# A change to a kernel

A Trainium2 kernel in raw Bass. Each change is traced through the code before it is run; then its result is given, and at the end why.

## The inputs

From the reference program:

~~~python
D_MODEL = 2048
BATCH = 1
SEQ = 512
DEPTH = 2
DEC_BATCH = 8
DEC_SEQ = 4
PAST_LEN = 2048
PAGE_SIZE = 128
WINDOW = 128
ATT_HEAD_DIM = 64
ATT_Q_HEADS = D_MODEL // ATT_HEAD_DIM
ATT_KV_HEADS = 8
ATT_GROUP = ATT_Q_HEADS // ATT_KV_HEADS
ATT_INNER = ATT_Q_HEADS * ATT_HEAD_DIM
ATT_KV_WIDTH = ATT_KV_HEADS * ATT_HEAD_DIM
ATT_BLOCK = WINDOW
ATT_IN_COLS = ATT_INNER + 2 * ATT_KV_WIDTH + ATT_INNER
M_HEADS = 8
M_DV = D_MODEL // M_HEADS
M_DK = M_DV // 2
M_QK_WIDTH = M_HEADS * M_DK
M_INNER = M_HEADS * M_DV
M_CHUNK = 64
M_IN_COLS = 2 * M_QK_WIDTH + 3 * M_INNER + 2 * M_HEADS
N_ATT_LAYERS = (DEPTH + 1) // 2
N_MLSTM_LAYERS = DEPTH // 2
NORM_EPS = 1e-6
kernel_name = "hybrid_swa_sink_mlstm_sandwich_adaln_step"
_drawn_inputs = setup_inputs
def setup_inputs(seed: int = 0) -> dict:
    key = jax.random.key(seed)
    ks = jax.random.split(key, 24)
    f32 = jnp.float32
    w_buf = min(WINDOW, PAST_LEN)
    nrm = lambda k, shape, s=1.0: (jax.random.normal(k, shape, f32) * s).astype(f32)
    b_if_i = nrm(ks[18], (N_MLSTM_LAYERS, M_HEADS), 0.1)
    b_if_f = jnp.broadcast_to(jnp.linspace(3.0, 6.0, M_HEADS, dtype=f32), (N_MLSTM_LAYERS, M_HEADS)) \
        + nrm(ks[19], (N_MLSTM_LAYERS, M_HEADS), 0.1)
    return {
        "x_prompt": nrm(ks[0], (BATCH, SEQ, D_MODEL)),
        "x_sample": nrm(ks[1], (DEC_BATCH, DEC_SEQ, D_MODEL)),
        "c_prompt": nrm(ks[2], (BATCH, D_MODEL)),
        "c_sample": nrm(ks[3], (DEC_BATCH, D_MODEL)),
        "cache_k": nrm(ks[4], (N_ATT_LAYERS, DEC_BATCH, w_buf, ATT_KV_HEADS, ATT_HEAD_DIM)),
        "cache_v": nrm(ks[5], (N_ATT_LAYERS, DEC_BATCH, w_buf, ATT_KV_HEADS, ATT_HEAD_DIM)),
        "state_C": nrm(ks[6], (N_MLSTM_LAYERS, DEC_BATCH, M_HEADS, M_DK, M_DV)),
        "state_n": nrm(ks[7], (N_MLSTM_LAYERS, DEC_BATCH, M_HEADS, M_DK)),
        "state_m": nrm(ks[8], (N_MLSTM_LAYERS, DEC_BATCH, M_HEADS)),
        "w_ada": nrm(ks[9], (DEPTH, D_MODEL, 3 * D_MODEL), 0.5 * D_MODEL ** -0.5),
        "b_ada": nrm(ks[10], (DEPTH, 3 * D_MODEL), 0.02),
        "g_pre": 1.0 + nrm(ks[11], (DEPTH, D_MODEL), 0.02),
        "g_post": 1.0 + nrm(ks[12], (DEPTH, D_MODEL), 0.02),
        "w_in_attn": nrm(ks[13], (N_ATT_LAYERS, D_MODEL, ATT_IN_COLS), D_MODEL ** -0.5),
        "sinks": nrm(ks[14], (N_ATT_LAYERS, ATT_Q_HEADS), 0.5),
        "w_out_attn": nrm(ks[15], (N_ATT_LAYERS, ATT_INNER, D_MODEL), ATT_INNER ** -0.5),
        "w_in_mlstm": nrm(ks[16], (N_MLSTM_LAYERS, D_MODEL, M_IN_COLS), D_MODEL ** -0.5),
        "b_if_mlstm": jnp.concatenate([b_if_i, b_if_f], axis=-1),
        "g_head_mlstm": 1.0 + nrm(ks[20], (N_MLSTM_LAYERS, M_HEADS, M_DV), 0.02),
        "w_out_mlstm": nrm(ks[17], (N_MLSTM_LAYERS, M_INNER, D_MODEL), M_INNER ** -0.5),
    }
def setup_inputs(seed=0):
    import zlib
    import numpy as np
    out = dict(_drawn_inputs(seed))
    spreads = {}
    factors = {'g_post': 5.008, 'g_head_mlstm': 8.0}
    for name, (base, spread) in spreads.items():
        noise = np.random.default_rng([zlib.crc32(name.encode()), seed]).standard_normal(out[name].shape)
        drawn = base * np.exp(spread * noise) if base else spread * noise
        out[name] = __import__('jax').numpy.asarray(drawn.astype(out[name].dtype))
    for name, factor in factors.items():
        out[name] = (out[name] * factor).astype(out[name].dtype)
    return out
~~~

## The kernel

This version passes the check below. Parts that the changes do not touch are left out, as marked.

~~~python
from contextlib import ExitStack
import numpy as np
import concourse.bass as bass
from concourse import mybir
F32 = mybir.dt.float32
F32R = mybir.dt.float32r
ALU = mybir.AluOpType
ACT = mybir.ActivationFunctionType
AX = mybir.AxisListType.X
ds = bass.ds
P = 128
D = 2048
KT = D // P
TP = 512
NB, ND = 8, 4
TS = NB * ND
T = TP + TS
# ... lines 18 to 20 left out
QH, KVH, HD = 32, 8, 64
GR = 4
MH, DK, DV = 8, 128, 256
NC_ = TP // P
# ... lines 25 to 32 stand in the diff
    return {ph: sum(n * sum(size(k) for k in ks) for p, n, ks in PHASES[:i])
            for i, (ph, _, _) in enumerate(PHASES)}
UNITS = dict.fromkeys("ZOQKVYG", 1) | {"A": 8}
# ... lines 36 to 39 left out
FREED0 = {w: first_of(PHASES, lambda k, w=w: int(OWNER[k] == w)) for w in "ad"}
RAW0 = UNIT0["l0"]
SEGS = dict(out0=[(0, 4, (0, 2 * D, 8)), (4, 8, (1, 0, 12)), (12, 2, None)],
            out1=[(0, 4, (1, 2 * D, 20)), (4, 10, None)])
# ... lines 44 to 49 stand in the diff
C_NEGD, C_NEGS = 305, 305 + 768
# ... lines 51 to 86 left out
def offsets(sizes, at=0):
# ... lines 88 to 94 left out
XW = offsets([("x", KT * T), ("sq", 2 * T), ("r", T), ("vec", P)])
# ... lines 96 to 103 left out
def val(base, per, it, k=0):
    r, c = it
    n = base + c * per + k
    return n if r is None else r * per + n
# ... lines 108 to 111 left out
        self.eng, self.sem, self.base, self.k, self.it, self.per = eng, sem, 0, 0, (None, 0), 0
# ... lines 113 to 117 left out
        self.base, self.k, self.it, self.per = self.base + self.k, 0, (reg, 0), per
    def leave(self, iters):
        assert self.k == self.per, f"a loop body has {self.k} steps, not {self.per}"
        self.base, self.k, self.it, self.per = self.base + iters * self.per, 0, (None, 0), 0
def trunk(nc, x_prompt, x_sample, c_prompt, c_sample, cache_k, cache_v, state_C, state_n, state_m,
# ... lines 123 to 125 left out
    with ExitStack() as ctx:
# ... lines 127 to 133 left out
        raw = [sb(f"raw{i}", [P, D]) for i in range(2)]
# ... lines 135 to 140 left out
        fix = sb("fix", [P, C_FIX])
# ... lines 142 to 147 left out
        MX = ctx.enter_context(nc.psum_tensor("MX", [P, 4, 512], F32))
# ... lines 149 to 151 left out
        ident = fix[:, C_ID:C_ID + P]
        ones = fix[:, C_ONE:C_ONE + P]
        xw = area(XW, "x").rearrange("p (k t) -> p k t", k=KT)
# ... lines 155 to 185 left out
        GP = slice(64, 64 + MH)
        BP = slice(96, 96 + MH)
        R = rows[GP, :].rearrange("p (j t) -> p j t", j=3)
        RB = rows[BP, :].rearrange("p (j t) -> p j t", j=3)
        S = area(A1, "S").rearrange("p (c e) -> p c e", c=4)
# ... lines 191 to 198 left out
        Uc, wc = area(A1, "Uc"), area(A1, "wc")
        wb = area(A1, "wb").rearrange("p (h b) -> p h b", h=MH)
        nsT = area(A1, "nsT").rearrange("p (b h) -> p b h", b=NB)
        nout = area(A1, "nout")
        cm, sm, bm = area(A1, "cm"), area(A1, "sm"), area(A1, "bm")
        LI = area(A1, "h")[GP, 0:T]
        LF = area(A1, "h")[GP, T:2 * T]
        Ub = area(A1, "qa")[GP, :]
        Wr = area(A1, "qn")[GP, :]
        Bc = area(A1, "emt")[GP, :]
        Mr = area(A1, "S")[GP, 0:T]
        tg = area(A1, "D")[GP, 0:16]
        m0s = area(A1, "D")[GP, 16:24]
        bif = area(A1, "D")[GP, 24:26]
        nrow = area(A1, "wk")[0:64, 0:P]
        const_in, mask_in = sem("const_in"), sem("mask_in")
# ... lines 215 to 223 left out
        freed = {"a": sem("freed_a"), "d": sem("freed_d")}
# ... lines 225 to 238 left out
        x_ready = sem("x_ready")
# ... lines 240 to 246 left out
        dch, ach = sem("dch"), sem("ach")
        pads = sem("pads")
# ... lines 249 to 255 left out
        sc_ready, pmax_ready, pexp_ready, pn_ready = (sem("sc_ready"), sem("pmax_ready"),
                                                      sem("pexp_ready"), sem("pn_ready"))
        tr_ready, pt_done, pv_ready = sem("tr_ready"), sem("pt_done"), sem("pv_ready")
        om_done = sem("om_done")
        gl_in, gate_done = sem("gl_in"), sem("gate_done")
        gate_d, gate_a = sem("gate_d"), sem("gate_a")
        gate_ps, gate_v, gate_cols = sem("gate_ps"), sem("gate_v"), sem("gate_cols")
# ... lines 263 to 276 left out
        fin_ready, fin_a, fin_d = sem("fin_ready"), sem("fin_a"), sem("fin_d")
        out_done = sem("out_done")
        y_out = [sem("y_out0"), sem("y_out1")]
        def freed_at(ph, it, e):
            names = [p for p, _, _ in PHASES]
            while e < 0:
                r, c = it
                if r is None and c == 0:
                    ph = names[names.index(ph) - 1]
                    it = (None, ITERS[ph] - 1)
                else:
                    it = (r, c - 1)
                e += len(KINDS[ph])
            w = OWNER[KINDS[ph][e]]
            per = sum(OWNER[k] == w for k in KINDS[ph])
            upto = sum(OWNER[k] == w for k in KINDS[ph][:e + 1])
            return freed[w], val(FREED0[w][ph], per, it, upto)
        def unit_no(ph, it, e, j=0):
# ... lines 295 to 298 left out
        def slot_of(ph, e, j=0):
# ... lines 300 to 302 left out
        def landed_at(ph, it, e, j=0):
            ks = KINDS[ph]
            per = sum(UNITS[k] for k in ks)
            at = UNIT0[ph] + sum(UNITS[k] for k in ks[:e]) + j - RAW0
# ... lines 307 to 311 left out
        def two(ap):
# ... lines 313 to 318 stand in the diff
            k = 2 * (u % 8)
# ... lines 320 to 327 left out
        def _(sp):
# ... lines 329 to 348 left out
            def layer0(it):
                r, c = it
                g = c if r is None else r + c
                nz = nq = 0
                for e, kind in enumerate(L0K):
                    if kind == "Z":
                        col = g * 512 + (3072 + 128 * nz)
                        nz += 1
                    elif kind == "Q":
                        col = g * 512 + 128 * nq
                        nq += 1
                    elif kind == "K":
                        col = g * 128 + 2048
                    else:
                        col = g * 128 + 2560
                    load("l0", it, e, 0, win0[:, :, ds(col, P)])
# ... lines 365 to 396 left out
            def layer1(it):
                r, c = it
                h = c if r is None else r + c
                seen = dict.fromkeys("ZOQKV", 0)
                start = dict(Q=0, K=1024, V=2048, O=4096, Z=6144)
                for e, kind in enumerate(L1K):
                    width = P if kind in "QK" else DV
                    load("l1", it, e, 0, win1[:, :, ds(h * width + (start[kind] + P * seen[kind]), P)])
                    seen[kind] += 1
# ... lines 406 to 411 left out
        def _(pool):
# ... lines 413 to 503 left out
            def states(it, more):
# ... lines 505 to 510 left out
                new, at = fixed(pool, val(0, NB, it, NB)), fixed(pool, h)
# ... lines 512 to 526 left out
            pool.wait_ge(cs_out, 16 * MH)
            pool.wait_ge(Sp_out, 16 + 16 * MH)
            pool.wait_ge(head_done, 1 + MH)
            bias(20)
            for a in range(21, 24):
# ... lines 532 to 545 stand in the diff
            def ada_products(ph, it, e, mid=None):
                pair = pair_of(ph, e)
                for j in range(8):
                    s = j // 2 % 2
                    pe.wait_ge(lo_done, unit_no(ph, it, e, j) + 1)
                    for k in range(2):
                        lhsT = cT[:, (2 * j + k) * 18:(2 * j + k) * 18 + P]
                        at = SW * (j % 2) + k * 512
# ... lines 554 to 568 left out
            def entry(ph, it, e, points={}, h_base=None):
                s, pair = slot_of(ph, e), pair_of(ph, e)
                se, v = freed_at(ph, it, e - 2)
# ... lines 572 to 617 left out
            it0 = (None, 0)
            for e in range(8):
# ... lines 620 to 631 left out
                ada_products("ada0", it0, e, between)
# ... lines 633 to 639 stand in the diff
                    tr(MX[:, 0, P * c:P * c + P], vT[:, P * c:P * c + P], ident)
                tr(MX[:, 1, 0:P], kT[:, P + 384:P + 512], ident)
                tr(MX[0:TS, 1, P:2 * P], vT[:, TP:T], ident)
                tr(MX[0:TS, 1, 2 * P:3 * P], kT[:, P + TP:P + T], ident).then_inc(tv_ready, 1)
# ... lines 644 to 682 left out
            def scores(m, x):
# ... lines 684 to 689 stand in the diff
                              kk[hs, P * b:P * b + 2 * P], start=True, stop=True)
                last.then_inc(sc_ready, 1)
            def p_turn(m, x):
# ... lines 693 to 695 left out
                last.then_inc(tr_ready, 1)
# ... lines 697 to 711 left out
            def attend(m, p):
                if p == 0:
                    kv_turn(m)
                if p in (2, 5):
                    if p == 5:
                        sample_pv(m, 0)
                    sample_scores(m, p // 3)
                if p in (4, 8):
                    sample_turn(m, p // 8)
                if p == 9:
# ... lines 722 to 744 stand in the diff
                pe.wait_ge(ct_ready, 1)
                pe.wait_ge(u_lo_done, at)
# ... lines 747 to 762 left out
            def out_product(ph, h_base, n):
                def one(k, seg, r, i):
                    pe.wait_ge(freed["a"], r * 2 + (FREED0["a"][ph] + k - 1))
                    pe.wait_ge(lo_done, r * 2 + (UNIT0[ph] + k + 1))
                    points = {}
                    if seg and seg[2]:
# ... lines 769 to 772 left out
                                strip(r * (2 * STRIPS) + (first + j), j)
# ... lines 774 to 779 stand in the diff
                for k in range(KT - 2, KT):
# ... lines 781 to 784 left out
                last.then_inc(sums_ready, 1)
# ... lines 786 to 801 stand in the diff
                            tr(MX[:, bank, P * c:P * c + P], src[:, P * c:P * c + P], ident)
                    for j, src in enumerate((k1, v1[:, 0, :], v1[:, 1, :])):
# ... lines 804 to 860 left out
                if p == 8:
                    pe.wait_ge(cnew_done, val(0, NB, m, NB))
# ... lines 863 to 865 left out
                    for f in range(2):
                        for blk in range(2):
# ... lines 868 to 897 stand in the diff
            chain = Chain(act, ach)
            fn = act.activation
            it0 = (None, 0)
            act.dma_start(c_rows[0:1, :], c_prompt).then_inc(c_in, 16)
            act.dma_start(c_rows[1:NSEQ, :], c_sample).then_inc(c_in, 16)
            act.dma_start(fix[:, :], const[:, 0:C_FIX]).then_inc(const_in, 16)
# ... lines 904 to 911 left out
            def round_hi(ph, it, e, j=0):
                if ph == "ada0":
                    u = 8 * e + j
                    act.wait_ge(a0_in[u // 2 % 4], 16 * (u // 8 + 1))
                    if u >= 4:
                        act.wait_ge(w_used, u - 3)
                    fn(half_unit(w_hi, u), half_raw(u), ACT.Copy).then_inc(hi_done, 1)
                    return
                s = slot_of(ph, e, j)
                act.wait_ge(w_in[s], landed_at(ph, it, e, j))
                act.wait_ge(w_used, unit_no(ph, it, e, j - 1))
                if ph == "gate":
                    fn(w_hi[s][:, :].rearrange("p (k a n) -> p k a n", k=KT, n=32)[:, :, 0:2, 0:8],
                       raw[s][:, 0:KT * 16].rearrange("p (k a n) -> p k a n", k=KT, n=8),
                       ACT.Copy).then_inc(hi_done, 1)
                    return
                fn(w_hi[s][:, :], raw[s][:, :], ACT.Copy).then_inc(hi_done, 1)
# ... lines 929 to 1012 left out
            def empty0(it, m, e, nq, nz):
# ... lines 1014 to 1020 left out
                if kind == "Q":
# ... lines 1022 to 1027 left out
                    fn(qS[:, TS * nq:TS * nq + TS], PJ[:, 2 * pair + 1, TP - HT:HT], ACT.Copy,
                       scale=sc).then_inc(freed["a"], 1)
                if kind == "K":
                    if m is not None:
                        act.wait_ge(sc_ready, val(0, 16, m, 16))
                    chain(fn(two(kT[:, P:]), pj(pair), ACT.Copy))
                    chain(fn(two(kS[0:64, P:]), pj(pair, slice(64, 128)), ACT.Copy))
# ... lines 1035 to 1040 stand in the diff
                    if e:
# ... lines 1042 to 1061 stand in the diff
            def out_product(ph):
                def empty(k, used, blk):
# ... lines 1064 to 1068 left out
                    fn(obuf[:, ds(blk, 1), :].rearrange("p o (a t) -> p (o a) t", a=2), pj(pair),
                       ACT.Copy).then_inc(freed["a"], 1)
# ... lines 1071 to 1075 left out
                for seg in SEGS[ph]:
                    for r, i, k in blocks_of(act, ph, seg):
                        if not seg[2]:
                            ahead(k, r)
                        else:
# ... lines 1081 to 1089 left out
                            fn(misc[32:50, 0:512], MX[0:18, 2, :], ACT.Copy).then_inc(mod_copied, 1)
# ... lines 1091 to 1097 left out
            root(2)
# ... lines 1099 to 1116 stand in the diff
                if p == 0:
                    act.wait_ge(tr1_ready, val(0, 1, m, 1))
                    for j in range(2):
                        fn(vt1[:, :, P * j:P * j + P], MX[:, 1 + j, :].rearrange("p (c e) -> p c e", c=4),
                           ACT.Copy).then_inc(vt_done, 1)
                    fn(vs, MX[0:TS, 3, P:3 * P], ACT.Copy).then_inc(vt_done, 1)
# ... lines 1123 to 1148 left out
            def empty1(it, m, e, seen):
                kind, pair = L1K[e], pair_of("l1", e)
                act.wait_ge(w_used, ended("l1", it, e))
                r, c = it
                h = c if r is None else r + c
                if kind == "Z":
                    fn(obuf[:, ds(h * 2 + seen, 1), :].rearrange("p o (a t) -> p (o a) t", a=2), pj(pair),
                       ACT.Tanh, scale=0.5).then_inc(th_done, 1)
                if kind == "O":
                    fn(two(misc[:, :]), pj(pair), ACT.Tanh, scale=0.5).then_inc(th_done, 1)
                if kind in "QKV":
                    if m is not None:
                        if kind == "V":
                            act.wait_ge(ss1_ready, val(0, 1, m, 1))
                        else:
                            act.wait_ge(hout_done, val(0, 1, m, 1))
# ... lines 1165 to 1200 stand in the diff
            tt, ts, stt, cp = dve.tensor_tensor, dve.tensor_scalar, dve.scalar_tensor_tensor, dve.tensor_copy
            it0 = (None, 0)
            chain(dve.memset(cT[:, :].bitcast(mybir.dt.uint32), 0))
            dve.memset(st[:, :], 0.0).then_inc(om_done, 1)
            dve.drain().then_inc(head_done, 1)
            dve.drain().then_inc(mod_taken, 1)
# ... lines 1207 to 1238 left out
            def inv_rms(n):
                if n % 2:
                    dve.wait_ge(sq_used, KT * n)
                else:
                    dve.wait_ge(sums_ready, n // 2)
                ts(two(rB), MX[:, 0:2, 0:HT], 1.0 / D, EPS, ALU.mult, ALU.add).then_inc(ms_ready, 1)
                dve.wait_ge(rt_ready, n)
                chain(dve.reciprocal(rB, rB))
# ... lines 1247 to 1301 left out
            dve.wait_ge(spilled, 16)
# ... lines 1303 to 1313 stand in the diff
                chain(stt(SPs[:, 0:1024], negs[:, 0:1024], slope, MX[:, 0:2, :].rearrange("p a t -> p (a t)"),
# ... lines 1315 to 1318 left out
                tt(st[:, 3:4], st[:, 1:2], nsk, ALU.subtract).then_inc(smax_ready, 1)
# ... lines 1320 to 1324 left out
            def gate_sample(m, half):
                r, c = m
                g = c if r is None else r + c
                dve.wait_ge(pvs_ready, val(0, 2, m, half + 1))
                hs = slice(64 * half, 64 * half + 64)
                ob = obuf[hs, ds(g * 4, 4), TP:T]
                tt(ob, ob, MX[hs, 3, 0:P].rearrange("p (k t) -> p k t", k=4), ALU.mult).then_inc(om_done, 1)
            def soft(m, x):
                r, c = m
                g = c if r is None else r + c
# ... lines 1335 to 1340 stand in the diff
                          ALU.mult, ALU.add))
# ... lines 1342 to 1344 left out
                tt(st[:, o + 4:o + 6], st[:, o + 2:o + 4], nsk, ALU.subtract).then_inc(pmax_ready, 1)
# ... lines 1346 to 1361 left out
            def attend(m, p):
                if p == 0:
                    dve.wait_ge(ck_ready, val(0, 1, m, 1))
                    for j in range(2):
                        cols = slice(512 * j, 512 * j + 512)
# ... lines 1367 to 1378 stand in the diff
                if 11 <= p < 27:
                    norm(m, p - 11)
                if 13 <= p < 27:
                    gate_prompt(m, p - 13)
                if p == 27:
                    gate_prompt(m, 14)
                    gate_prompt(m, 15)
            def empty_z(ph, it, e, blk, nth):
# ... lines 1387 to 1392 stand in the diff
                nz = 0
                for e in range(len(L0K) + 1):
                    if e:
# ... lines 1396 to 1415 stand in the diff
            split_out(1)
            def out_product(ph):
                base = KT if ph == "out0" else 3 * KT
                dve.memset(rB, 0.0).then_inc(acc_done, 1)
                def ahead(k, r):
                    s = slot_of(ph, k + 1)
                    dve.wait_ge(hi_done, r * 2 + (UNIT0[ph] + k + 2))
                    tt(w_lo[s][:, :], raw[s][:, :], w_hi[s][:, :].bitcast(F32), ALU.subtract).then_inc(lo_done, 1)
                def add(k, r):
# ... lines 1425 to 1446 left out
                if ph == "out0":
# ... lines 1448 to 1457 stand in the diff
                chain(tt(ys, ys, rB[:, TP:T].unsqueeze(1).broadcast_to([P, KT, TS]), ALU.mult))
# ... lines 1459 to 1477 left out
            out_product("out0")
# ... lines 1479 to 1536 stand in the diff
                if p == 0:
                    ts(rows[BP, :], rows[GP, :], fix[GP, ds(h + (C_ID + 64), 1)], None, ALU.mult).then_inc(rb_done, 1)
# ... lines 1539 to 1608 left out
            def empty1(it, e, seen):
# ... lines 1610 to 1616 stand in the diff
                    dve.wait_ge(th_done, val(4 * GR, 4, it, order))
# ... lines 1618 to 1624 stand in the diff
                        empty1(it, e - 1, seen[L1K[e - 1]])
# ... lines 1626 to 1644 stand in the diff
            split_out(3)
            dve.wait_ge(cs_out, 16 * MH)
# ... lines 1647 to 1659 stand in the diff
_OUTS = [(1, TP, D), (NB, ND, D), (1, 1, WIN, KVH, HD), (1, 1, WIN, KVH, HD), (1, NB, WIN, KVH, HD),
# ... lines 1661 to 1677 left out
~~~

## The check

Each version is built for the chip and then run in the instruction-level simulator with its race detector on. The run must end, and the outputs must be finite and agree with the reference within bounds. A version can fail by a data race, a semaphore race, a deadlock, NaN or inf, wrong values, a read of memory that it has not written, or a refusal by the build. The simulator fills memory that was never written with NaN and refuses most reads of bytes that still belong to an earlier tile.

## Change 1, to the kernel above

~~~diff
--- before.py
+++ after.py
@@ -25,8 +25,8 @@
 EPS = 1e-6
 BIG = -1e30
 OWNER = dict(A="d", Z="d", O="d", Q="a", K="a", V="a", Y="a", G="a")
-L0K = "ZZZZQVQQQK"
-L1K = "ZOZOQKVV"
+L0K = "VQQQQKZZZZ"
+L1K = "QKVVZOZO"
 PHASES = [("ada0", 1, "A" * 8), ("l0", GR, L0K), ("out0", 1, "Y" * KT), ("gate", 1, "G"),
           ("l1", MH, L1K), ("out1", 1, "Y" * KT)]
 def first_of(kinds, size):
@@ -44,6 +44,7 @@
 SQ_PARTS = [range(0, 5), range(5, 10), range(10, KT)]
 STRIPS = 8
 RING = 4
+PIECES = [(kg, t) for kg in range(4) for t in range(5)]
 SW = 2 * 512
 C_ID, C_ONE, C_SLP, C_SLS, C_SEL = 0, 128, 256, 288, 296
 C_FIX = 305
@@ -313,6 +314,12 @@
             return ap.rearrange("p (a t) -> p a t", a=2)
         def per_seq(ap):
             return ap.unsqueeze(3).broadcast_to([P, ap.shape[1], NB, ND])
+        def attend_points(e, i):
+            p = 3 * (e - L0K.index("Z")) + i
+            return (0, p) if p >= 0 else (1, 3 * (len(L0K) - L0K.index("Z") + e) + i)
+        def memory_points(e, i):
+            p = 2 * (e - L1K.index("Z")) + i
+            return (0, p) if p >= 0 else (1, 2 * (len(L1K) - L1K.index("Z") + e) + i)
         def half_unit(w, u):
             return w[u // 2 % 2][:, SW * (u % 2):SW * (u % 2) + SW].rearrange("p (k n) -> p k n", k=2)
         def half_raw(u):
@@ -532,14 +539,14 @@
                 bias(a)
             pool.wait_ge(u_used, RING + 16 * STRIPS)
             pool.dma_start(xflat, x_spill).then_inc(reloaded, 16)
-            for t in range(5):
-                pool.wait_ge(fin_a, 2 * (t + 1))
-                pool.wait_ge(fin_d, 2 * (t + 1))
-                dst = y_prompt[0, P * t:P * t + P, :] if t < 4 else y_sample.rearrange("b t d -> (b t) d")
-                n = P if t < 4 else TS
-                pool.dma_start(dst, raw[t % 2][0:n, :]).then_inc(y_out[t % 2], 16)
-            pool.wait_ge(y_out[0], 48)
-            pool.wait_ge(y_out[1], 32)
+            for n, (kg, t) in enumerate(PIECES):
+                pool.wait_ge(fin_a, n + 1)
+                rows_, cols = (P if t < 4 else TS), slice(512 * kg, 512 * kg + 512)
+                dst = y_prompt[0, P * t:P * t + P, cols] if t < 4 else y_sample.rearrange("b t d -> (b t) d")[:, cols]
+                pool.dma_start(dst, raw[n // 4 % 2][0:rows_, 512 * (n % 4):512 * (n % 4) + 512])\
+                    .then_inc(y_out[n // 4 % 2], 16)
+            pool.wait_ge(y_out[0], 16 * 12)
+            pool.wait_ge(y_out[1], 16 * 8)
         @block.tensor
         def _(pe):
             mm, tr = pe.matmul, pe.transpose
@@ -633,7 +640,7 @@
             sums(0, SQ_PARTS[2])
             ada_turn("ada0", it0, 7, 7)
             def kv_turn(m):
-                se, v = freed_at("l0", m, len(L0K) - 1)
+                se, v = freed_at("l0", m, L0K.index("K"))
                 pe.wait_ge(se, v)
                 pe.wait_ge(om_done, val(1, 18, m))
                 for c in range(4):
@@ -684,6 +691,8 @@
                 j, bp, half = step(x)
                 hs = slice(64 * half, 64 * half + 64)
                 kk = kT if j // 2 == half else kS
+                if x >= 2:
+                    pe.wait_ge(pmax_ready, val(0, 16, m, x - 1))
                 for bl in range(2):
                     b = 2 * bp + bl
                     last = mm(MX[:, half, 256 * bl:256 * bl + 256], q0[hs, j, P * b:P * b + P],
@@ -722,23 +731,26 @@
                     sample_pv(m, 1)
                 if 0 <= p - 13 < 15:
                     pv(m, p - 13)
+                if 0 <= p - 10 < 16:
+                    scores(m, p - 10)
                 if 0 <= p - 12 < 16:
                     p_turn(m, p - 12)
-                if 0 <= p - 10 < 16:
-                    scores(m, p - 10)
                 if p == 27:
                     pv(m, 15)
             POINTS = (4, 10, KT - 1)
-            def layer0(it, m, h_base=None):
+            def layer0(it, prev, h_base=None):
                 for e in range(len(L0K)):
                     points = {}
-                    if m is not None:
-                        points = {k: (lambda p=3 * e + i: attend(m, p)) for i, k in enumerate(POINTS)}
+                    for i, k in enumerate(POINTS):
+                        age, p = attend_points(e, i)
+                        m = (it, prev)[age]
+                        if m is not None:
+                            points[k] = lambda m=m, p=p: attend(m, p)
                     entry("l0", it, e, points, h_base if e == 0 else None)
             layer0((None, 0), None, 0)
             with pe.Fori(0, GR - 1) as r:
                 layer0((r, 1), (r, 0))
-            for p in range(28):
+            for p in range(3 * L0K.count("Z"), 28):
                 attend((None, GR - 1), p)
             def strip(n, j, r=0):
                 at = fixed(pe, n + 1)
@@ -774,6 +786,8 @@
                         points = {at: (lambda j=j: strips([j])) for j, at in enumerate((4, 5, 6, 8, 9, 10, 12, 13))}
                         points[KT - 1] = lambda: turn_group(r * 2 + g)
                     block(slot_of(ph, k), pair_of(ph, k), points, h_base if k == 0 else None)
+                pe.wait_ge(*freed_at(ph, it0, -2))
+                pe.wait_ge(*freed_at(ph, it0, -1))
                 for seg in SEGS[ph]:
                     for r, i, k in blocks_of(pe, ph, seg):
                         one(k, seg, r, i)
@@ -786,16 +800,17 @@
             out_product("out0", KT, 2)
             sums(2 * KT)
             entry("gate", it0, 0, {}, 2 * KT)
-            pe.wait_ge(gate_d, 1)
-            for c in range(5):
-                n = P if c < 4 else TS
-                tr(MX[0:n, 0, 8 * c:8 * c + 8], Ub[:, P * c:P * c + n], ident[GP, 64:72])
-                tr(MX[0:n, 1, 8 * c:8 * c + 8], Wr[:, P * c:P * c + n], ident[GP, 64:72])
-            pe.wait_ge(gl_in, 96)
-            tr(MX[:, 2, 0:64], nrow, ident[0:64, 0:64]).then_inc(gate_ps, 1)
+            def gate_turn():
+                pe.wait_ge(gate_d, 1)
+                for c in range(5):
+                    n = P if c < 4 else TS
+                    tr(MX[0:n, 0, 8 * c:8 * c + 8], Ub[:, P * c:P * c + n], ident[GP, 64:72])
+                    tr(MX[0:n, 1, 8 * c:8 * c + 8], Wr[:, P * c:P * c + n], ident[GP, 64:72])
+                pe.wait_ge(gl_in, 96)
+                tr(MX[:, 2, 0:64], nrow, ident[0:64, 0:64]).then_inc(gate_ps, 1)
             def memory(m, p):
                 if p == 0:
-                    pe.wait_ge(*freed_at("l1", m, 7))
+                    pe.wait_ge(*freed_at("l1", m, L1K.rindex("V")))
                     pe.wait_ge(head_done, val(1, 1, m))
                     for bank, src in ((0, k1), (1, v1[:, 0, :]), (2, v1[:, 1, :])):
                         for c in range(4):
@@ -868,30 +883,35 @@
                             last = mm(MX[:, 1 + f, 0:HT], ones, hsq[:, blk, HT * f:HT * f + HT],
                                       start=(blk == 0), stop=(blk == 1))
                     last.then_inc(ss1_ready, 1)
-            def layer1(it, m):
+            def layer1(it, prev):
                 for e in range(len(L1K)):
                     points = {}
-                    if m is not None:
-                        points = {k: (lambda p=2 * e + i: memory(m, p)) for i, k in enumerate((7, KT - 1))}
+                    for i, k in enumerate((7, KT - 1)):
+                        age, p = memory_points(e, i)
+                        m = (it, prev)[age]
+                        if m is not None:
+                            points[k] = lambda m=m, p=p: memory(m, p)
+                        elif e == 3 and i == 0:
+                            points[k] = gate_turn
+                    if prev is None and e == 4:
+                        pe.wait_ge(gate_cols, 1)
                     entry("l1", it, e, points)
             layer1((None, 0), None)
-            pe.wait_ge(gate_cols, 1)
             with pe.Fori(0, MH - 1) as r:
                 layer1((r, 1), (r, 0))
-            for p in range(16):
-                memory((None, MH - 1), p)
+            memory((None, MH - 1), 8)
             pe.wait_ge(head_done, 1 + MH)
             tr(MX[0:72, 0, 0:P], nout, ident).then_inc(nT_ps, 1)
             pe.wait_ge(nT_done, 1)
             out_product("out1", 3 * KT, 4)
-            pe.wait_ge(x_ready, 2 * KT)
-            for t in range(5):
-                n = P if t < 4 else TS
-                if t:
-                    pe.wait_ge(fin_a, 2 * t)
-                    pe.wait_ge(fin_d, 2 * t)
-                for k in range(KT):
-                    last = tr(MX[0:n, k // 4, P * (k % 4):P * (k % 4) + P], xw[:, k, P * t:P * t + n], ident)
+            for n, (kg, t) in enumerate(PIECES):
+                w = P if t < 4 else TS
+                if t == 0:
+                    pe.wait_ge(x_ready, KT + 4 * kg + 4)
+                if n >= 4:
+                    pe.wait_ge(fin_a, n - 3)
+                for k in range(4):
+                    last = tr(MX[0:w, n % 4, P * k:P * k + P], xw[:, 4 * kg + k, P * t:P * t + w], ident)
                 last.then_inc(fin_ready, 1)
         @block.scalar
         def _(act):
@@ -1035,6 +1055,10 @@
                     fn(two(kS[64:128, P:]), pj(pair, slice(0, 64)), ACT.Copy).then_inc(freed["a"], 1)
                 if kind == "V":
                     fn(two(vT), pj(pair), ACT.Copy).then_inc(freed["a"], 1)
+            def point(it, prev, e, i):
+                age, p = attend_points(e, i)
+                if (it, prev)[age] is not None:
+                    attend((it, prev)[age], p)
             def layer0(it, m):
                 nq = nz = 0
                 for e in range(len(L0K) + 1):
@@ -1042,20 +1066,18 @@
                         empty0(it, m, e - 1, nq, nz)
                         nq += L0K[e - 1] == "Q"
                         nz += L0K[e - 1] == "Z"
-                    if m is not None and e:
-                        attend(m, 3 * e - 1)
+                        point(it, m, e - 1, 2)
                     if e < len(L0K):
                         round_hi("l0", it, e + 1)
-                        if m is not None:
-                            attend(m, 3 * e)
-                            attend(m, 3 * e + 1)
+                        point(it, m, e, 0)
+                        point(it, m, e, 1)
             layer0((None, 0), None)
             LOOP_A = 4 * 2 + 2
             with act.Fori(0, GR - 1) as r:
                 chain.enter(r, LOOP_A)
                 layer0((r, 1), (r, 0))
             chain.leave(GR - 1)
-            for p in range(28):
+            for p in range(3 * L0K.count("Z"), 28):
                 attend((None, GR - 1), p)
             act.wait_ge(om_done, 1 + 18 * GR)
             split_out()
@@ -1099,18 +1121,19 @@
             squares(2 * KT, x_from=0)
             root(3)
             modulate(1, 1)
+            round_hi("l1", it0, 0)
             act.wait_ge(w_used, ended("gate", it0, 0))
             act.wait_ge(spilled, 32)
             act.wait_ge(h_ready, 3 * KT)
             fn(two(LI), pj(pair_of("gate", 0), slice(0, 8)), ACT.Copy).then_inc(gate_a, 1)
             fn(two(LF), pj(pair_of("gate", 0), slice(32, 40)), ACT.Copy).then_inc(freed["a"], 1)
-            round_hi("l1", it0, 0)
-            act.wait_ge(gate_v, 1)
-            chain(fn(Bc, Bc, ACT.Exp, scale=-1.0))
-            fn(Bc, Bc, ACT.Ln, bias=1.0).then_inc(gate_a, 1)
-            act.wait_ge(gate_v, 2)
-            fn(R[:, 1, :], R[:, 1, :], ACT.Exp).then_inc(gate_a, 1)
-            fn(Wr, Wr, ACT.Exp).then_inc(gate_a, 1)
+            def gates():
+                act.wait_ge(gate_v, 1)
+                chain(fn(Bc, Bc, ACT.Exp, scale=-1.0))
+                fn(Bc, Bc, ACT.Ln, bias=1.0).then_inc(gate_a, 1)
+                act.wait_ge(gate_v, 2)
+                fn(R[:, 1, :], R[:, 1, :], ACT.Exp).then_inc(gate_a, 1)
+                fn(Wr, Wr, ACT.Exp).then_inc(gate_a, 1)
             def memory(m, p):
                 r, c = m
                 h = c if r is None else r + c
@@ -1165,36 +1188,37 @@
                     dst = {"Q": q1, "K": k1, "V": v1[:, seen, :]}[kind]
                     fn(two(dst), pj(pair), ACT.Copy,
                        scale=float(DK) ** -0.5 if kind == "Q" else 1.0).then_inc(freed["a"], 1)
-            def layer1(it, m):
+            def layer1(it, prev):
                 seen = dict.fromkeys("ZOQKV", 0)
                 for e in range(len(L1K) + 1):
                     if e:
-                        empty1(it, m, e - 1, seen[L1K[e - 1]])
+                        empty1(it, prev, e - 1, seen[L1K[e - 1]])
                         seen[L1K[e - 1]] += 1
                     if e < len(L1K):
                         round_hi("l1", it, e + 1)
-                    if m is not None:
-                        if e:
-                            memory(m, 2 * e - 1)
-                        if e < len(L1K):
-                            memory(m, 2 * e)
+                    if prev is None and e == 1:
+                        gates()
+                    for at, i in ((e - 1, 1), (e, 0)):
+                        if 0 <= at < len(L1K):
+                            age, p = memory_points(at, i)
+                            if (it, prev)[age] is not None:
+                                memory((it, prev)[age], p)
             layer1((None, 0), None)
             with act.Fori(0, MH - 1) as r:
                 layer1((r, 1), (r, 0))
-            for p in range(16):
-                memory((None, MH - 1), p)
+            memory((None, MH - 1), 8)
             act.wait_ge(head_done, 1 + MH)
             split_out()
             act.wait_ge(cs_out, 16 * MH)
             out_product("out1")
             root(4)
-            for t in range(5):
-                n = P if t < 4 else TS
-                act.wait_ge(fin_ready, t + 1)
-                if t >= 2:
-                    act.wait_ge(y_out[t % 2], 16 * (t // 2))
-                for b in range(2):
-                    fn(raw[t % 2][0:n, 512 * b:512 * b + 512], MX[0:n, b, :], ACT.Copy).then_inc(fin_a, 1)
+            for n, (kg, t) in enumerate(PIECES):
+                w = P if t < 4 else TS
+                act.wait_ge(fin_ready, n + 1)
+                if n >= 8:
+                    act.wait_ge(y_out[n // 4 % 2], 16 * 4 * (n // 8))
+                fn(raw[n // 4 % 2][0:w, 512 * (n % 4):512 * (n % 4) + 512], MX[0:w, n % 4, :], ACT.Copy)\
+                    .then_inc(fin_a, 1)
         @block.vector
         def _(dve):
             chain = Chain(dve, dch)
@@ -1303,11 +1327,10 @@
             dve.wait_ge(h_ready, KT)
             dve.memset(kT[:, 0:P], 0.0).then_inc(pads, 1)
             dve.memset(kS[:, 0:P], 0.0).then_inc(pads, 1)
-            dve.wait_ge(mask_in, 32)
-            dve.wait_ge(pads, 2)
             def soft_sample(m, half):
                 r, c = m
                 g = c if r is None else r + c
+                dve.wait_ge(mask_in, 32)
                 dve.wait_ge(ss_ready, val(0, 2, m, half + 1))
                 slope = fix[:, ds(g * 2 + (C_SLS + half), 1)]
                 nsk = nsink[:, ds(g + (QH + 4 * half), 1)]
@@ -1335,6 +1358,8 @@
                 j, bp, half = x // 4, x // 2 % 2, x % 2
                 pb, o = PP[x % 2], 8 + 16 * (x % 2)
                 dve.wait_ge(sc_ready, val(0, 16, m, x + 1))
+                if x >= 2:
+                    dve.wait_ge(tr_ready, val(0, 16, m, x - 1))
                 head = g * 8 + (2 * j + half)
                 nsk = nsink[:, ds(head, 1)].broadcast_to([P, 2])
                 chain(stt(pb, negd[:, 256 * bp:256 * bp + 512], fix[:, ds(head + C_SLP, 1)], MX[:, half, :],
@@ -1367,12 +1392,11 @@
                         cp(ckT[:, cols], MX[:, 2 + j, :]).then_inc(ck_done, 1)
                         cp(ckS[0:64, cols], MX[64:128, 2 + j, :]).then_inc(ck_done, 1)
                         cp(ckS[64:128, cols], MX[0:64, 2 + j, :]).then_inc(ck_done, 1)
-                if p == 5:
-                    gate_sample(m, 0)
                 if p in (2, 5):
                     soft_sample(m, p // 3)
                     norm_sample(m, p // 3)
-                if p == 9:
+                if p == 12:
+                    gate_sample(m, 0)
                     gate_sample(m, 1)
                 if 10 <= p < 26:
                     soft(m, p - 10)
@@ -1387,6 +1411,10 @@
                 dve.wait_ge(th_done, nth)
                 ob = obuf[:, ds(blk, 1), :].rearrange("p o (a t) -> p (o a) t", a=2)
                 stt(ob, ob, 1.0, pj(pair_of(ph, e)), ALU.add, ALU.mult).then_inc(freed["d"], 1)
+            def point(it, prev, e, i):
+                age, p = attend_points(e, i)
+                if (it, prev)[age] is not None:
+                    attend((it, prev)[age], p)
             def layer0(it, m):
                 r, c = it
                 g = c if r is None else r + c
@@ -1396,20 +1424,18 @@
                         if L0K[e - 1] == "Z":
                             empty_z("l0", it, e - 1, g * 4 + nz, val(0, 4, it, nz + 1))
                             nz += 1
-                        if m is not None:
-                            attend(m, 3 * e - 1)
+                        point(it, m, e - 1, 2)
                     if e < len(L0K):
                         split_lo("l0", it, e + 1)
-                        if m is not None:
-                            attend(m, 3 * e)
-                            attend(m, 3 * e + 1)
+                        point(it, m, e, 0)
+                        point(it, m, e, 1)
             LOOP_D = 2 * (4 + 2) + 16 * (3 + 2)
             layer0((None, 0), None)
             with dve.Fori(0, GR - 1) as r:
                 chain.enter(r, LOOP_D)
                 layer0((r, 1), (r, 0))
             chain.leave(GR - 1)
-            for p in range(28):
+            for p in range(3 * L0K.count("Z"), 28):
                 attend((None, GR - 1), p)
             dve.wait_ge(om_done, 1 + 18 * GR)
             dve.memset(st[:, 0:1], 0.0).then_inc(u_used, RING)
@@ -1448,10 +1474,10 @@
                     split_lo("gate", it0, 0)
                 add(KT - 1, 0)
             def residual(l, n):
-                inv_rms(n)
                 G = modT[:, 48 * l + 32:48 * l + 48, :]
                 gp = gT[:, 32 + KT * l:32 + KT * l + KT].unsqueeze(2).broadcast_to([P, KT, NSEQ])
                 chain(tt(G, G, gp, ALU.mult))
+                inv_rms(n)
                 dve.wait_ge(freed["a"], FREED0["a"]["out0" if l == 0 else "out1"] + KT)
                 dve.wait_ge(reloaded, 16 * (l + 1))
                 ys, xs = obuf[:, :, TP:T], xw[:, :, TP:T]
@@ -1479,58 +1505,60 @@
             residual(0, 2)
             dve.wait_ge(x_ready, KT)
             norm_split(1, 3)
-            dve.wait_ge(gate_a, 1)
-            dve.wait_ge(freed["a"], FREED0["a"]["gate"] + 1)
-            dve.wait_ge(gl_in, 96)
-            chain(ts(LI, LI, bif[:, 0:1], None, ALU.add))
-            chain(ts(LF, LF, bif[:, 1:2], None, ALU.add))
-            chain(ts(Bc, LF, -1.0, None, ALU.mult))
-            tt(Bc, Bc, LF, ALU.max).then_inc(gate_v, 1)
             split_lo("l1", it0, 0)
-            dve.wait_ge(gate_a, 2)
-            chain(ts(LF, LF, 0.0, None, ALU.min))
-            chain(tt(LF, LF, Bc, ALU.subtract))
-            orow = fix[GP, C_ONE:C_ONE + P]
-            for ch in range(4):
-                cc = slice(P * ch, P * ch + P)
-                chain(dve.tensor_tensor_scan(Bc[:, cc], orow, LF[:, cc], 0.0, ALU.mult, ALU.add))
-            B4 = Bc[:, TP:T].rearrange("p (b t) -> p b t", t=ND)
-            F4 = LF[:, TP:T].rearrange("p (b t) -> p b t", t=ND)
-            chain(cp(B4[:, :, 0], F4[:, :, 0]))
-            for t in range(1, ND):
-                chain(tt(B4[:, :, t], B4[:, :, t - 1], F4[:, :, t], ALU.add))
-            chain(tt(Ub, LI, Bc, ALU.subtract))
-            chain(dve.memset(tg[:, 0:1], 0.0))
-            for ch in range(4):
-                cc = slice(P * ch, P * ch + P)
-                chain(dve.tensor_tensor_scan(Mr[:, cc], orow, Ub[:, cc], tg[:, ch:ch + 1], ALU.mult, ALU.max))
-                end = P * ch + P - 1
-                chain(tt(tg[:, ch + 1:ch + 2], Bc[:, end:end + 1], Mr[:, end:end + 1], ALU.add))
-                chain(ts(R[:, 1, cc], Mr[:, cc], tg[:, ch:ch + 1], -1.0, ALU.subtract, ALU.mult))
-                chain(ts(Wr[:, cc], Ub[:, cc], Mr[:, end:end + 1], None, ALU.subtract))
-            M4 = Mr[:, TP:T].rearrange("p (b t) -> p b t", t=ND)
-            U4 = Ub[:, TP:T].rearrange("p (b t) -> p b t", t=ND)
-            chain(tt(M4[:, :, 0], m0s, U4[:, :, 0], ALU.max))
-            for t in range(1, ND):
-                chain(tt(M4[:, :, t], M4[:, :, t - 1], U4[:, :, t], ALU.max))
-            chain(tt(R[:, 1, TP:T].rearrange("p (b t) -> p b t", t=ND), m0s.unsqueeze(2).broadcast_to([MH, NB, ND]),
-                     M4, ALU.subtract))
-            chain(tt(Wr[:, TP:T].rearrange("p (b t) -> p b t", t=ND), U4,
-                     M4[:, :, 3:4].broadcast_to([MH, NB, ND]), ALU.subtract))
-            chain(ts(R[:, 0, :], Mr, -1.0, None, ALU.mult))
-            tt(R[:, 2, :], Bc, Mr, ALU.add).then_inc(gate_v, 1)
-            dve.wait_ge(gate_v, 2)
-            dve.wait_ge(gate_a, 4)
-            dve.drain().then_inc(gate_d, 1)
-            dve.drain().then_inc(gate_done, 1)
-            dve.wait_ge(gate_ps, 1)
-            for src, dst in ((0, Uc), (1, wc)):
-                chain(cp(dst[:, 0:32], MX[:, src, 0:32]))
-                chain(cp(dst[0:TS, 32:40], MX[0:TS, src, 32:40]))
-            chain(cp(nsT.rearrange("p b h -> p (b h)"), MX[:, 2, 0:64]))
-            chain(tt(wb[0:TS], wc[0:TS, 32:40].unsqueeze(2).broadcast_to([TS, MH, NB]),
-                     bm[0:TS, :].unsqueeze(1).broadcast_to([TS, MH, NB]), ALU.mult))
-            dve.drain().then_inc(gate_cols, 1)
+            def gates():
+                dve.wait_ge(gate_a, 1)
+                dve.wait_ge(freed["a"], FREED0["a"]["gate"] + 1)
+                dve.wait_ge(gl_in, 96)
+                chain(ts(LI, LI, bif[:, 0:1], None, ALU.add))
+                chain(ts(LF, LF, bif[:, 1:2], None, ALU.add))
+                chain(ts(Bc, LF, -1.0, None, ALU.mult))
+                tt(Bc, Bc, LF, ALU.max).then_inc(gate_v, 1)
+                dve.wait_ge(gate_a, 2)
+                chain(ts(LF, LF, 0.0, None, ALU.min))
+                chain(tt(LF, LF, Bc, ALU.subtract))
+                orow = fix[GP, C_ONE:C_ONE + P]
+                for ch in range(4):
+                    cc = slice(P * ch, P * ch + P)
+                    chain(dve.tensor_tensor_scan(Bc[:, cc], orow, LF[:, cc], 0.0, ALU.mult, ALU.add))
+                B4 = Bc[:, TP:T].rearrange("p (b t) -> p b t", t=ND)
+                F4 = LF[:, TP:T].rearrange("p (b t) -> p b t", t=ND)
+                chain(cp(B4[:, :, 0], F4[:, :, 0]))
+                for t in range(1, ND):
+                    chain(tt(B4[:, :, t], B4[:, :, t - 1], F4[:, :, t], ALU.add))
+                chain(tt(Ub, LI, Bc, ALU.subtract))
+                chain(dve.memset(tg[:, 0:1], 0.0))
+                for ch in range(4):
+                    cc = slice(P * ch, P * ch + P)
+                    chain(dve.tensor_tensor_scan(Mr[:, cc], orow, Ub[:, cc], tg[:, ch:ch + 1], ALU.mult, ALU.max))
+                    end = P * ch + P - 1
+                    chain(tt(tg[:, ch + 1:ch + 2], Bc[:, end:end + 1], Mr[:, end:end + 1], ALU.add))
+                    chain(ts(R[:, 1, cc], Mr[:, cc], tg[:, ch:ch + 1], -1.0, ALU.subtract, ALU.mult))
+                    chain(ts(Wr[:, cc], Ub[:, cc], Mr[:, end:end + 1], None, ALU.subtract))
+                M4 = Mr[:, TP:T].rearrange("p (b t) -> p b t", t=ND)
+                U4 = Ub[:, TP:T].rearrange("p (b t) -> p b t", t=ND)
+                chain(tt(M4[:, :, 0], m0s, U4[:, :, 0], ALU.max))
+                for t in range(1, ND):
+                    chain(tt(M4[:, :, t], M4[:, :, t - 1], U4[:, :, t], ALU.max))
+                chain(tt(R[:, 1, TP:T].rearrange("p (b t) -> p b t", t=ND), m0s.unsqueeze(2).broadcast_to([MH, NB, ND]),
+                         M4, ALU.subtract))
+                chain(tt(Wr[:, TP:T].rearrange("p (b t) -> p b t", t=ND), U4,
+                         M4[:, :, 3:4].broadcast_to([MH, NB, ND]), ALU.subtract))
+                chain(ts(R[:, 0, :], Mr, -1.0, None, ALU.mult))
+                tt(R[:, 2, :], Bc, Mr, ALU.add).then_inc(gate_v, 1)
+                dve.wait_ge(gate_v, 2)
+                dve.wait_ge(gate_a, 4)
+                dve.drain().then_inc(gate_d, 1)
+                dve.drain().then_inc(gate_done, 1)
+            def gate_columns():
+                dve.wait_ge(gate_ps, 1)
+                for src, dst in ((0, Uc), (1, wc)):
+                    chain(cp(dst[:, 0:32], MX[:, src, 0:32]))
+                    chain(cp(dst[0:TS, 32:40], MX[0:TS, src, 32:40]))
+                chain(cp(nsT.rearrange("p b h -> p (b h)"), MX[:, 2, 0:64]))
+                chain(tt(wb[0:TS], wc[0:TS, 32:40].unsqueeze(2).broadcast_to([TS, MH, NB]),
+                         bm[0:TS, :].unsqueeze(1).broadcast_to([TS, MH, NB]), ALU.mult))
+                dve.drain().then_inc(gate_cols, 1)
             def memory(m, p):
                 r, c = m
                 h = c if r is None else r + c
@@ -1610,7 +1638,7 @@
                 kind = L1K[e]
                 r, c = it
                 h = c if r is None else r + c
-                order = e + 1
+                order = e - 3
                 if kind == "Z":
                     empty_z("l1", it, e, h * 2 + seen, val(4 * GR, 4, it, order))
                 if kind == "O":
@@ -1618,7 +1646,7 @@
                     dve.wait_ge(*freed_at("l1", it, e - 1))
                     ob = obuf[:, ds(h * 2 + seen, 1), :].rearrange("p o t -> p (o t)")
                     stt(ob, misc[:, :], 1.0, ob, ALU.add, ALU.mult).then_inc(freed["d"], 1)
-            def layer1(it, m):
+            def layer1(it, prev):
                 seen = dict.fromkeys("ZOQKV", 0)
                 for e in range(len(L1K) + 1):
                     if e:
@@ -1626,19 +1654,22 @@
                         seen[L1K[e - 1]] += 1
                     if e < len(L1K):
                         split_lo("l1", it, e + 1)
-                    if m is not None:
-                        if e:
-                            memory(m, 2 * e - 1)
-                        if e < len(L1K):
-                            memory(m, 2 * e)
+                    if prev is None and e == 1:
+                        gates()
+                    if prev is None and e == 4:
+                        gate_columns()
+                    for at, i in ((e - 1, 1), (e, 0)):
+                        if 0 <= at < len(L1K):
+                            age, p = memory_points(at, i)
+                            if (it, prev)[age] is not None:
+                                memory((it, prev)[age], p)
             LOOP_M = 1 + (2 + 9 + 2) + 3 + 2 + (2 + 2 + 1)
             layer1((None, 0), None)
             with dve.Fori(0, MH - 1) as r:
                 chain.enter(r, LOOP_M)
                 layer1((r, 1), (r, 0))
             chain.leave(MH - 1)
-            for p in range(16):
-                memory((None, MH - 1), p)
+            memory((None, MH - 1), 8)
             dve.wait_ge(nT_ps, 1)
             cp(area(A1, "wk")[0:72, 0:P], MX[0:72, 0, 0:P]).then_inc(nT_done, 1)
             dve.wait_ge(head_done, 1 + MH)
@@ -1647,13 +1678,6 @@
             dve.wait_ge(Sp_out, 16 + 16 * MH)
             out_product("out1")
             residual(1, 4)
-            for t in range(5):
-                n = P if t < 4 else TS
-                dve.wait_ge(fin_ready, t + 1)
-                if t >= 2:
-                    dve.wait_ge(y_out[t % 2], 16 * (t // 2))
-                for b in range(2, 4):
-                    cp(raw[t % 2][0:n, 512 * b:512 * b + 512], MX[0:n, b, :]).then_inc(fin_d, 1)
 _INS = ["x_prompt", "x_sample", "c_prompt", "c_sample", "cache_k", "cache_v", "state_C", "state_n", "state_m",
         "w_ada", "b_ada", "g_pre", "g_post", "w_in_attn", "sinks", "w_out_attn", "w_in_mlstm", "b_if_mlstm",
         "g_head_mlstm", "w_out_mlstm"]
~~~

### Trace

1. Hunks in order.
- `L0K="VQQQQKZZZZ"` and `L1K="QKVVZOZO"` alter which kind stands at each entry and with it the `freed` counts.
- `PIECES` has 20 pieces. `attend_points` and `memory_points` give an age and a p.
- Pool: 20 output DMAs from `raw`, on `y_out`, waiting only on `fin_a`.
- PE: `kv_turn` index; new `pmax_ready` wait in `scores`; scores placed before `p_turn`; new layer loops and tails; two `freed` waits before out products; `gate_turn` as a point; final transposes on MX bank n%4.
- ACT: points, `gates()`, memory tail of p=8 only, final copies.
- DVE: `wait_ge(pads, 2)` removed, `mask_in` wait moved, `tr_ready` wait in `soft`, `gate_sample(m,0)` moved from p=5 to p=12, `gates` and `gate_columns`, `order = e - 3`, G product before `inv_rms`, final copies removed.

2. Attend points. `L0K.index("Z")` is 6 and the length is 10. e=6,i=0 gives (0,0) and e=9,i=2 gives (0,11). e=0,i=0 gives (1,12), e=5,i=0 gives (1,27), and e=5,i=1 and i=2 give 28 and 29, which match no printed branch. The tail is `range(3 * 4, 28)`. Every head group gets 0..27 once: group 0 starts outside the loop, trip r finishes r and starts r+1, and the tail finishes group 3. The Chain steps per trip stay one full set, so `LOOP_D` (92) and `LOOP_A` (10) still match `leave`.

3. Does `kv_turn` read K before it is there? It runs at entry 6, k=4, and waits `freed_at("l0", m, 5)`. ACT empties e=5 at its turn e=6, before point (6,0). It also waits `om_done, val(1, 18, m)`, all of the previous group. DVE finished p=27 of that group at point (5,0), earlier in its stream. No cycle.

4. Are K, Q and V overwritten too soon? The K copy waits `sc_ready` 16 of the previous group. Score 15 is at p=25, entry 4,i=1, before the K entry ends. Block j of q0 is last scored at p=13+4j: 13, 17, 21, 25. Q blocks end with entries 1 to 4, when p is 17, 20, 23, 26. Each end lies past its last score, so a wait there can be met. V overwrites vT, whose only printed reader, `kv_turn`, ran in the previous trip with `tv_ready` behind it.

5. Swap of scores and `p_turn`. Score x reuses bank `half`, last written by x-2. `pmax_ready >= x-1` means soft x-2 has read it. `soft` x reuses `PP[x % 2]`, read by `p_turn(x-2)`, and `tr_ready >= x-1` covers that. At p=12 PE issues scores(2), then p_turn(0); DVE runs soft(2), waiting on sc_ready 3 and tr_ready 1; p_turn(0) needs norm(0), issued by DVE at p=11. At p=13 pv(0) precedes scores(3), and the sample gates at DVE p=12 come before soft(3). x=15 follows the same pattern, so the ring turns.

6. `gate_sample(m,0)` at p=12. obuf needs all four Z blocks. The last is emptied at DVE turn e=10, before the next trip's p=12. The PSUM source is `MX[hs,3,0:P]`, with half 0 on partitions 0-63 and half 1 on 64-127. If `sample_pv(m,1)` at p=9 waited on the first gate's `om_done`, or `sample_turn` at p=8 wrote bank 3, this would hang or spoil the result. Those lines (644 to 682, 697 to 711) are left out. The printed lines show disjoint quadrants and nothing more.

7. `pads`. The removed DVE wait covered the two memsets of kT and kS columns 0:P, which scores read at b=0. `scores` and `kv_turn` print no wait on `pads`. A PE wait may stand in a left-out line. The memsets keep a semaphore of their own instead of `chain`, which suits a consumer on another engine. VectorE is strict FIFO, with many waited instructions between the memsets and the first score. The Trainium skill on VectorE warns about same-engine read-after-write without a semaphore; here the reader is PE. This stays open as a possible race.

8. `mask_in` is waited in `soft_sample`, p=2, before soft at p=10 reads negd on the same engine. That closes it.

9. Out products. `one` waits only `freed["a"]`, but l0 now ends in Z, owner d. The new `freed_at(ph, it0, -2)` and `-1` resolve to (None,3), e=8 and 9, counts 15 and 16 past base. Both pairs are covered; out1 gets e=6,7 of l1 the same way.

10. Memory points. e=4 gives (0,0), e=7,i=1 gives (0,7), e=0,i=0 gives (1,8). The PE body of `memory` ends with its p==8 block, so one call finishes it there. ACT and DVE bodies are partly left out; a larger p there would leave `head_done` short.

11. l1 data. Z and O entries 4..7 give `order` 1..4. The second O overwrites `misc`: PE entry 7 waits `freed_at` e=5, the DVE read of the first O, and ACT waits the end of entry 7. The final multiply of a head falls at p=8 of the next trip, after O e=7 is emptied. Q and K wait `hout_done`, from p≤8; V waits `ss1_ready`, made at entry 0.

12. Gates. DVE runs split_lo(2), then `gates`; ACT round_hi(2), then `gates`. gate_a 1, gate_v 1, gate_a 2, gate_v 2, gate_a 4 alternate without a cycle. PE needs lo of unit 3 for entry 3, split at DVE turn 2, after gates. `gate_turn` is at entry 3,k=7; DVE turn 4 does split_lo(5), then `gate_columns`. Unit 5 needs only units up to 3 used, so PE stopping before entry 4 on `gate_cols` does not block it. Memory p=0 writes MX after that wait. q1 is now written before the gates finish; the scratch names are h, qa, qn, emt, S, D and wk, none of them q1, k1 or v1, but their areas are left out.

13. Final pieces. n=4 waits fin_a 1, n=19 waits 16: bank n%4 is empty. ACT n=8 waits y_out0 at 64, n=12 y_out1 at 64, n=16 y_out0 at 128. A group's increments start only after the earlier group is complete, so 64 can be met in one way. Totals are 12×16 and 8×16. `x_ready` is KT+4 up to 2KT; the increments are left out, but `x_ready, KT` after residual 0 fits one per block. ACT alone reads PSUM, so no bank clash with DVE.

14. G product before `inv_rms`: it is chained and touches only modT and gT, not MX.

15. Weighing. No printed line gives a certain fault. Open places are the pads ordering (a data race), the bank 3 result held to p=12 (deadlock or values), and the shortened memory tail. The riskiest new access is the reuse of score banks, closed by `pe.wait_ge(pmax_ready, val(0, 16, m, x - 1))`. The forecast is a pass, with a race over the pads as the chief alternative.

Verdict before the run: it passes the check (chance of passing: 66 in 100).

### Result

The version passed the check.

## Why change 1 passed

A near version failed with a data race:

~~~text
PsumBankConflict: PSUM bank conflict (core 0): PE WRITE(MX) and the earlier DVE READ(MX) both use PSUM bank 4, partitions 0-31, and nothing orders them: the earlier instruction is DVE instruction #169 and engine PE is only synchronized with DVE instructions through #168.
[cut]
~~~

From that version to this one:

~~~diff
--- before.py
+++ after.py
@@ -692,4 +692,6 @@
                 hs = slice(64 * half, 64 * half + 64)
                 kk = kT if j // 2 == half else kS
+                if x >= 2:
+                    pe.wait_ge(pmax_ready, val(0, 16, m, x - 1))
                 for bl in range(2):
                     b = 2 * bp + bl
~~~

The place most easily broken is the score bank. The change issues `scores(m, p - 10)` before `p_turn(m, p - 12)`, so at p=12 PE writes scores(2) into `MX[:, 0, ...]` with p_turn(0) still to come. `half` is `x % 2`, so that bank holds scores(0) until DVE's soft(0) has read it. In the old order p_turn(0) came first; its wait is left out, but it consumes the normalised result of soft(0), which likely protected the bank.

The line that now keeps it right is `pe.wait_ge(pmax_ready, val(0, 16, m, x - 1))`. `pmax_ready` rises once per soft, on a `tt` that follows the chained `stt` reading `MX[:, half, :]`. The count x-1 therefore means soft(x-2) has read its bank.

The near version lacks just these two lines. Its message reports a PE write of MX against an earlier DVE read in PSUM bank 4, with PE synchronized only through DVE #168 while the read is #169. The pair is likely scores(2) against soft(0); the message does not name them. The rule comes from the message, and the PSUM page agrees: a TensorE write and a VectorE read of one bank and quadrant must be ordered. The reverse hazard, on `PP[x % 2]`, is held by the new `tr_ready` wait in `soft`.

The trace in hindsight. The forecast was right. Step 5 decided it: it pairs score x with soft x-2 on the same bank and closes it with the `pmax_ready` wait, and step 15 names that line as the riskiest access. 

The result settles, for the simulator, the doubts left open in step 6 (bank 3 held until p=12), step 7 (the removed `pads` wait) and step 10 (the memory tail of p=8 alone). None showed a race, a hang or wrong values. Those three rested on left-out lines, as did the scratch areas in step 12 and the `x_ready` increments in step 13. On a chip they are not run.

To carry over. When a reorder puts a PSUM write ahead of the step whose wait used to imply that the bank had been read, look for a direct wait on the reader's semaphore and count it for the first reuse of the bank.
